# A change to a kernel

A Trainium2 kernel in Tile. Each change is traced through the code before it is run; then its result is given, and at the end why.

## The inputs

From the reference program:

~~~python
D_MODEL = 1024
BATCH = 1
SEQ = 256
DEPTH = 1
D_POOL = D_MODEL // 2
POOL_WINDOWS = (2, 4, 8, 16)
N_POOL_GROUPS = len(POOL_WINDOWS)
POOL_GROUP_DIM = D_POOL // N_POOL_GROUPS
V_HEAD_DIM = 64
N_HEADS = (D_MODEL // 2) // V_HEAD_DIM
D_ATTN = N_HEADS * V_HEAD_DIM
D_MIX = D_POOL + D_ATTN
QK_NOPE_DIM = 64
QK_ROPE_DIM = 32
QK_DIM = QK_NOPE_DIM + QK_ROPE_DIM
Q_LORA_RANK = D_MODEL // 4
KV_LORA_RANK = D_MODEL // 8
ROPE_THETA = 10000.0
Q_BLOCK = 128
D_IN_PROJ = D_POOL + Q_LORA_RANK + KV_LORA_RANK + QK_ROPE_DIM
N_EXPERTS = 32
TOP_K = 4
D_EXPERT = D_MODEL
SWIGLU_ALPHA = 1.702
SWIGLU_LIMIT = 7.0
MOE_BLOCK = 128
RMS_EPS = 1e-6
HEAD_DIM = 64
N_HEADS_2 = D_MODEL // HEAD_DIM
ML_HEADS = N_HEADS_2 // 4
FOX_HEADS = (N_HEADS_2 - ML_HEADS) // 2
MOBA_HEADS = N_HEADS_2 - ML_HEADS - FOX_HEADS
FOX_W = FOX_HEADS * HEAD_DIM
ML_W = ML_HEADS * HEAD_DIM
MOBA_W = MOBA_HEADS * HEAD_DIM
ML_CHUNK = 64
ML_CONV = 4
MOBA_BLOCK = 256
MOBA_TOPK = 3
ALIBI_MAX = 8.0
def setup_inputs(seed=0):
    out = dict(first_inputs(seed))
    for name, value in second_inputs(seed + 1).items():
        if name != "x":
            out[name + "_2"] = value
    return out
def setup_inputs(seed=0):
    import zlib
    import numpy as np
    out = dict(_drawn_inputs(seed))
    spreads = {}
    factors = {'b_gate_up': 8.0,
     'b_down': 8.0,
     'b_ada_2': 5.238,
     'norm1_g_2': 8.0,
     'norm2_g_2': 8.0,
     'fox_f_bias_2': 8.0,
     'fox_q_g_2': 8.0,
     'fox_k_g_2': 8.0,
     'ml_conv_b_2': 64.0,
     'ml_i_bias_2': 64.0,
     'ml_f_bias_2': 8.0,
     'ml_h_g_2': 53.041,
     'moba_q_g_2': 8.0,
     'moba_k_g_2': 8.0}
    for name, (base, spread) in spreads.items():
        noise = np.random.default_rng([zlib.crc32(name.encode()), seed]).standard_normal(out[name].shape)
        drawn = base * np.exp(spread * noise) if base else spread * noise
        out[name] = __import__('jax').numpy.asarray(drawn.astype(out[name].dtype))
    for name, factor in factors.items():
        out[name] = (out[name] * factor).astype(out[name].dtype)
    return out
~~~

## The kernel

This version passes the check below. Parts that the changes do not touch are left out, as marked.

~~~python
import math
from contextlib import contextmanager
import numpy as np
import concourse.bass as bass
import concourse.tile as tile
from concourse import mybir
from concourse._compat import with_exitstack
F32 = mybir.dt.float32
F32R = mybir.dt.float32r
BF = mybir.dt.bfloat16
I32 = mybir.dt.int32
U32 = mybir.dt.uint32
AF = mybir.ActivationFunctionType
OP = mybir.AluOpType
AX = mybir.AxisListType
PSUM = bass.MemoryType.PSUM
P = 128
T = 256
NT = 2
D = 1024
KD = 8
E = 32
CAP = 64
GRP = 4
OVF = 20
NH = 8
FOX, ML, MOBA = 6, 4, 6
FF = 2816
EPS = 1e-6
NEG = -1.0e30
MAGIC = 12582912.0
TWO_PI = 2.0 * math.pi
RING_W = 2048
KEPT = (0, 1, 2, 3, 4, 5, 8)
SPL = (6, 7, 12)
BIG = (10, 11)
YAT = 9
EXTRA = (16, 17, 18, 19, 20, 21) + BIG + (14, 15)
VECS = (("g_attn_norm", 8), ("g_q_a", 2), ("g_kv_a", 1), ("g_out_pool", 4), ("g_out_attn", 4), ("g_ffn_norm", 8),
        ("norm1_g_2", 8), ("norm2_g_2", 8), ("ml_conv_w_2", 16), ("ml_conv_b_2", 4), ("c_2", 8), ("ml_h_g_2", 2),
        ("b_ada_2", 48), ("fox_q_g_2", 1), ("fox_k_g_2", 1), ("moba_q_g_2", 1), ("moba_k_g_2", 1),
        ("g_final", 8), ("pool_scale", 4), ("b_pool", 4))
ROWS = ("b_router", "fox_f_bias_2", "ml_i_bias_2", "ml_f_bias_2")
COLS = {}
NVEC = 0
for _n, _c in VECS:
    COLS[_n] = NVEC
    NVEC += _c
def pack(inputs):
    arrays = {k: np.ascontiguousarray(v) for k, v in inputs.items()}
    cols = []
    for name, n in VECS:
        v = arrays.pop(name).reshape(-1)
        if v.size == 64:
            v = np.concatenate([v, v])
        cols.append(v.reshape(n, P).T)
    rows = np.concatenate([arrays.pop(name).reshape(1, -1) for name in ROWS], axis=1)
    cols.append(np.repeat(rows, P, axis=0))
    cols.append(np.ascontiguousarray(arrays.pop("positions").reshape(NT, P).T).view(np.float32))
    arrays["vecs"] = np.ascontiguousarray(np.concatenate(cols, axis=1))
    arrays["w_router"] = np.ascontiguousarray(arrays["w_router"].reshape(KD, P, E).transpose(1, 0, 2))
    bias = arrays["b_gate_up"].reshape(E, 2, 2, 512).transpose(2, 0, 1, 3)
    arrays["bias"] = np.ascontiguousarray(np.repeat(bias[:, None], 2, axis=1).reshape(P, 2, 512))
    def block(name, k, nk, o, n):
        w = arrays[name]
        w = w.reshape(-1, P, w.shape[-1])
        return w[k:k + nk, :, o:o + n].transpose(1, 0, 2)
    moe = np.empty((E, 6, P, 2 * RING_W), np.float32)
    wg, wd = arrays["w_gate_up"].reshape(E, 4, 2, P, 2 * D), arrays["w_down"].reshape(E, 2, 4, P, D)
    moe[:, :4] = wg.transpose(0, 1, 3, 2, 4).reshape(E, 4, P, 4 * D)
    moe[:, 4:] = wd.transpose(0, 1, 3, 2, 4).reshape(E, 2, P, 4 * D)
    rest = [block(*src).reshape(-1) for _, src in specs() if len(src) == 5 and src[0] != "moe"]
    for name in {src[0] for _, src in specs() if len(src) == 5 and src[0] != "moe"} | {"w_gate_up", "w_down"}:
        arrays.pop(name, None)
    arrays["moe"] = moe
    arrays["rest"] = np.concatenate(rest)
    return arrays
def specs():
    out = []
    def add(key, *src):
        out.append((key, src))
    for k, n in W_R:
        add(("w_r", k), "w_in", k, n, 512, 416)
    for k in range(0, KD, 4):
        add(("w_u", k), "w_in", k, 4, 0, 512)
    add("w_q_b", "w_q_b", 0, 2, 0, 768)
    add("w_kv_b", "w_kv_b", 0, 1, 0, 1024)
    nada = [0]
    def ada(n):
        for i in range(nada[0], nada[0] + n):
            o, m, k, j = ADA[i]
            add(("ada", i), "w_ada_2", k, j, o, m)
        nada[0] += n
    for g in HEAD:
        if g == "pool":
            add("w_pool", "w_pool", 0, 4, 0, P)
        elif g == "ada":
            ada(1)
        elif g < 2:
            add(("w_op", g), "w_out", 0, 4, g * 512, 512)
        else:
            add(("w_out", g), "w_out", g, 2, 0, 1024)
    def dn(e):
        n = 2 if e == E - 1 else 4
        for k in range(0, KD, n):
            add(("dn", e, k), "moe", e, 4 + k // 4, k % 4, n)
    for e in range(E):
        for k in range(0, KD, 2):
            add(("gu", e, k), "moe", e, k // 2, 0, 2)
            if (e, k) == BD_AT:
                add(("bd",), "b_down")
        if e and e != OVF + 1:
            dn(e - 1)
        if e in (OVF, E - 1):
            dn(e)
    off = {"fq": (0, 384), "fk": (384, 384), "fv": (768, 390), "mqk": (1158, 512), "mv": (1670, 256),
           "mo": (1926, 264), "bq": (2190, 384), "bk": (2574, 384), "bv": (2958, 384)}
    for g in PROJ:
        if isinstance(g, int):
            ada(g)
            continue
        h = int(g[-1])
        add((g[:-1], h), "w_in_2", 4 * h, 4, *off[g[:-1]])
    for k in range(0, KD, 2):
        add(("wo2", k), "w_out_2", k, 2, 0, 1024)
    ada(4)
    for b in range(FF // 256):
        add(("fg", b), "w_gate_up_2", 0, KD, b * 256, 256)
        add(("fu", b), "w_gate_up_2", 0, KD, FF + b * 256, 256)
        add(("fd", b), "w_down_2", 2 * b, 2, 0, 1024)
    return out
RS = -1.0 / 8192
PROJ = ('fv0', 3, 'fv1', 'mo0', 1, 'mo1', 1, 'fq0', 1, 'fq1', 'fk0', 'fk1', 1, 'mqk0', 1, 2, 'mqk1', 'mv0', 1, 'mv1',
        'bq0', 1, 'bq1', 'bk0', 'bk1', 'bv0', 'bv1')
ADA = [(0, 2048, k, 1) for k in range(8)] + [(2048, 2048, k, 1) for k in range(8)] + [
    (4096, 1024, k, 2) for k in range(0, 8, 2)] + [(5120, 1024, k, 2) for k in range(0, 8, 2)]
HEAD = ('ada', 'ada', 'ada', 'pool', 'ada', 'ada', 'ada', 'ada', 'ada', 0, 1, 4, 6)
W_R = ((0, 2), (2, 2), (4, 4))
WARM = (14, 24)
BD_AT = (9, 6)
MODE = "ddddpppp" "pppppppp" "ddpp" "pppp"
GRPS = (0, 8, 16, 20, 24)
STEPS = (3, 2, 0, 0)
ASTEP = 2
QSTEP = (0, 1)
ADAT = (10, 11, 13, 15, 15, 15, 16, 17, 18, 20, 20, 20, 20)
F1 = 2
HT = 3
W1 = (2, 0, 1, 1, 1, 1, 0, 0, 0)
W2 = (1, 1, 1, 1, 1, 1, 2, 2, 1, 1, 2, 1)
W3 = (2, 1, 2, 0, 1, 2, 2, 1, 2)
LAST = ('gu', 31, 4)
SCAT_AT, TURN_AT = 1, 5
class Net:
    def __init__(self, ctx, tc, a, out):
        self.tc, self.nc, self.a, self.out = tc, tc.nc, a, out
        self.const = ctx.enter_context(tc.tile_pool(name="const", bufs=1))
        self.ringp = ctx.enter_context(tc.tile_pool(name="ring", bufs=1))
        self.uid = 0
        self.space = [None] * 7
        self.phase(F32, 0, 1, 2, 3, 4)
        self.phase(F32R, 5)
        self.slots, self.held_by = sorted(KEPT + SPL + (YAT,)), {}
        self.kept = set(KEPT)
        self.turn = {"s": 0, "b": 0, "c": 0}
        self.ps = ctx.enter_context(tc.tile_pool(name="ps", bufs=4, space=PSUM))
        self.loads, self.tiles = [], {}
        self.issued = 0
    @contextmanager
    def ordered(self, *engines):
        bb = self.nc.cur_bb.bb
        n = len(bb.instructions)
        yield
        last = {}
        info = mybir.DependencyInfo(mybir.DependencyClass.NoSync, mybir.DependencyReason.DATA)
        for i in bb.instructions[n:]:
            if i.engine in engines:
                if i.engine in last:
                    self.tc.add_manual_dep(i, last[i.engine], info, reason="ordered")
                last[i.engine] = i.name
    def nm(self, s):
        self.uid += 1
        return f"{s}_{self.uid}"
    def tl(self, pool, shape, tag, bufs=1, dt=F32):
        return pool.tile(shape, dt, name=self.nm(tag), tag=tag, bufs=bufs)
    def acc(self):
        return self.ps.tile([P, 512], F32, name=self.nm("acc"), tag="acc", bufs=4)
    def tr(self):
        return self.ps.tile([P, 512], F32, name=self.nm("tr"), tag="tr", bufs=4)
    def plan(self, key, src, shape):
        self.loads.append((key, src, shape))
    def pick(self, n):
        free = [g for g in self.slots if self.issued < self.last or g in self.kept]
        if n == 1:
            return free[:1]
        for i, g in enumerate(free):
            if g ^ 1 in free[:i]:
                return [g & ~1, g | 1]
        return []
    def granule(self, g, n=1):
        return self.space[g // 2][:, g % 2 * RING_W:(g % 2 + n) * RING_W]
    def pump(self, upto=None):
        while self.issued < (upto or len(self.loads)):
            key, src, shape = self.loads[self.issued]
            n = 1
            for s in shape[1:]:
                n *= s
            got = self.pick(1 if n <= RING_W else 2)
            if not got:
                return
            for g in got:
                self.slots.remove(g)
            self.held_by[key] = got
            v = self.granule(got[0], len(got))[:shape[0], :n]
            if len(shape) == 3:
                v = v.rearrange("p (a b) -> p a b", a=shape[1])
            self.tc.keep_in_program_order(self.nc.sync.dma_start(v, src))
            self.tiles[key] = v
            self.issued += 1
    def phase(self, dt, *which):
        for i in which:
            self.space[i] = self.ringp.tile([P, RING_W * 2], dt, name=self.nm("ring"), tag=f"ring{i}", bufs=1)
    def next_of(self, tag, dt=F32R):
        i = self.turn[tag]
        self.turn[tag] = i + 1
        if tag == "c":
            return self.ringp.tile([P, RING_W], dt, name=self.nm("cols"), tag=f"cols{i % 2}", bufs=1)
        return self.granule((SPL if tag == "s" else BIG)[i % (3 if tag == "s" else 2)])
    def big(self, shape, dt, tag="b"):
        n = 1
        for d in shape[1:]:
            n *= d
        t = self.next_of(tag, dt)[:shape[0], :n]
        return t.rearrange("p (a b) -> p a b", a=shape[1])
    def deepen(self, ep):
        self.phase(F32, 5)
        self.slots.remove(12)
        self.space += [ep.tile([P, 2 * RING_W], F32, name=f"extra{i}") for i in range(4)]
        self.slots += EXTRA
        self.pump()
    def borrow(self, pool, dt):
        self.space[6] = pool.tile([P, RING_W], dt, name=self.nm("ring"))
    def chunk(self, key):
        return self.tiles[key]
    def release(self, key):
        self.slots += self.held_by.pop(key)
        self.pump()
    def table(self, i):
        nc = self.nc
        return nc.scalar.add_instruction(mybir.InstLoadActFuncSet(name=nc.get_next_instruction_name(),
                                                                  act_func_set_id=i, ins=[], outs=[]))
    def vcol(self, name, i=0, n=1):
        o = COLS[name] + i
        return self.vt[:, o:o + n]
    def mm(self, out, l, r, start, stop):
        self.nc.tensor.matmul(out, lhsT=l, rhs=r, start=start, stop=stop, skip_group_check=True)
    def mm3(self, out, l, r, start, stop):
        self.mm(out, l[0], r[0], start, False)
        self.mm(out, l[1], r[0], False, False)
        self.mm(out, l[0], r[1], False, stop)
    def pair(self, tag="s"):
        return self.next_of(tag)
# ... lines 263 to 276 left out
    def halves(self, w, t, pool=None):
        n = 1
        for d in w.shape[1:]:
            n *= d
        if pool is None:
            hi, lo = t[:, :n], t[:, RING_W // 2:RING_W // 2 + n]
        else:
            hi, lo = (self.tl(pool, [P, 1024], t, 3, F32R)[:, :n] for t in ("wh", "wl"))
        if len(w.shape) == 3:
            hi, lo = (t.rearrange("p (a b) -> p a b", a=w.shape[1]) for t in (hi, lo))
        return hi, lo
# ... lines 288 to 317 left out
    def meansq(self, dst, src, n, scratch):
        self.nc.scalar.activation(scratch, src, AF.Square, bias=0.0, scale=1.0 / math.sqrt(n), accum_out=dst)
    def warm(self, n):
        p = self.tr()
        for i in range(n):
            self.nc.tensor.transpose(p[:, :P], self.ident, self.ident)
    def rows_T(self, src, nk, k0, tt, hi, lo):
        nc = self.nc
        for g in range(0, nk, 4):
            p = self.tr()
            for j in range(4):
                nc.tensor.transpose(p[:, j * P:(j + 1) * P], src[:, (g + j) * P:(g + j + 1) * P], self.ident)
            t = p.rearrange("p (a b) -> p a b", a=4)
            dh, dl = (d[:, k0 + g:k0 + g + 4, tt * P:(tt + 1) * P] for d in (hi, lo))
            nc.scalar.copy(dh, t)
            nc.vector.tensor_tensor(dl, t, dh, op=OP.subtract)
    def plan_loads(self):
        a, at = self.a, 0
# ... lines 336 to 354 left out
    def constants(self):
        nc, a, c = self.nc, self.a, self.const
        self.eps = c.tile([P, 1], F32, name="eps")
        nc.vector.memset(self.eps, EPS)
        self.table(6)
        self.x = c.tile([P, NT, D], F32, name="x")
# ... lines 361 to 364 left out
        self.vt = c.tile([P, NVEC + 46 + NT], F32, name="vt")
# ... lines 366 to 368 left out
        self.ident = c.tile([P, P], F32, name="ident")
# ... lines 370 to 372 left out
    def constants2(self, hp):
        nc, a, c = self.nc, self.a, self.const
        self.dist = ji = c.tile([P, T], F32, name="ji")
# ... lines 376 to 378 left out
        self.tri = c.tile([P, P], F32, name="tri")
        nc.vector.tensor_scalar(self.tri, ji[:, :P], 0.0, None, op0=OP.is_ge)
        self.stri = c.tile([P, P], F32, name="stri")
        nc.vector.tensor_scalar(self.stri, ji[:, :P], 0.0, None, op0=OP.is_gt)
        self.ones = c.tile([P, P], F32, name="ones")
        nc.vector.memset(self.ones, 1.0)
        self.mask = c.tile([P, T], F32, name="mask")
# ... lines 386 to 388 left out
        self.iota_e = c.tile([P, E], F32, name="iota_e")
        nc.gpsimd.iota(self.iota_e, pattern=[[1, E]], base=0, channel_multiplier=0, allow_small_or_imprecise_dtypes=True)
        self.iota_c = c.tile([P, CAP], F32, name="iota_c")
# ... lines 392 to 394 left out
        self.bgu = c.tile([P, 2, 512], F32R, name="bgu")
        self.selb = c.tile([P, 2, E], F32, name="selb")
    def constants3(self):
        nc = self.nc
        nc.gpsimd.tensor_tensor(self.wrt, self.wrt, self.vcol("g_ffn_norm", 0, KD)[:, :, None].to_broadcast([P, KD, E]),
                                op=OP.mult)
        nc.gpsimd.memset(self.selb, 0.0)
        for q in range(4):
            r = slice(32 * q, 32 * q + 32)
            nc.gpsimd.tensor_copy(self.selb[r, q // 2, :], self.ident[r, r])
# ... lines 405 to 502 left out
    def head(self):
        nc, c = self.nc, self.const
        tl = self.tl
        with self.tc.tile_pool(name="hp", bufs=1, reuse_waits="tile") as hp:
# ... lines 507 to 514 left out
            ET = mybir.EngineType
# ... lines 516 to 530 left out
            H = lambda k, tt: (Hh[:, k, tt * P:(tt + 1) * P], Hl[:, k, tt * P:(tt + 1) * P])
# ... lines 532 to 611 left out
            def scores(h, p):
                self.mm(p[:, 0:P], qT[:, h, 0:P], kT[:, h, 0:P], True, True)
                self.mm(p[:, P:384], qT[:, h, P:T], kT[:, h, :], True, True)
            def finish(h, p, r):
                i = h // 2
                ya = tl(hp, [P, NT, P], "ya", 2)
                nc.vector.tensor_tensor(ya.rearrange("p t (h d) -> p t h d", h=2), p, r, op=OP.mult)
                late.append((i, ya))
            def flush():
                while late:
                    i, ya = late.pop()
                    q = self.tr()
                    for tt in range(NT):
                        nc.tensor.transpose(q[:, tt * P:(tt + 1) * P], ya[:, tt, :], self.ident)
                    nc.scalar.copy(Mh[:, 4 + i, :], q[:, :T])
                    nc.vector.tensor_tensor(Ml[:, 4 + i, :], q[:, :T], Mh[:, 4 + i, :], op=OP.subtract)
                    for tt in range(NT):
                        self.meansq(mq[:, tt, i:i + 1], ya[:, tt, :], 512, scr[:, tt * P:(tt + 1) * P])
            def wsplit(k, n):
                if k < 4:
                    return self.split(self.chunk(("w_op", n))[:, k:k + 2, :], hp, self.vcol("g_out_pool", k, 2))
                w = self.chunk(("w_out", k))[:, :, n * 512:(n + 1) * 512]
                return self.split(w, hp, self.vcol("g_out_attn", k - 4, 2))
            def wmm(p, w, k, tt, k0):
                for j in range(2):
                    l = (Mh[:, k + j, tt * P:(tt + 1) * P], Ml[:, k + j, tt * P:(tt + 1) * P])
                    self.mm3(p, l, (w[0][:, j], w[1][:, j]), k + j == k0, k + j == k0 + 3)
            def wadd(p, r, tt, n):
                d = self.x[:, tt, n * 512:(n + 1) * 512]
                nc.vector.scalar_tensor_tensor(d, p, r[:, tt:tt + 1], d, op0=OP.mult, op1=OP.add)
            def inv(ms, tag):
                r = self.rsqrt_act(hp, ms, tag, NT)
                nc.vector.tensor_scalar(r, r, -0.5, None, op0=OP.mult)
                return r
# ... lines 646 to 756 left out
    def ada_setup(self):
        nc, c = self.nc, self.const
        self.cs = c.tile([P, KD], F32, name="cs")
        v = self.vcol("c_2", 0, KD)
        nc.scalar.activation(self.cs, v, AF.Exp, bias=0.0, scale=-1.0)
        nc.vector.tensor_scalar(self.cs, self.cs, 1.0, None, op0=OP.add)
        nc.vector.reciprocal(self.cs, self.cs)
        nc.vector.tensor_tensor(self.cs, self.cs, v, op=OP.mult)
        self.mod = c.tile([P, 48], F32, name="mod")
        self.adan, self.aacc = 0, None
        self.mr = c.tile([P, 512], F32, name="mr")
# ... lines 768 to 807 left out
    def ada_to(self, n):
        self.ada_step(n - self.adan)
    def ada_finish(self, o, m):
        nc = self.nc
        n = m // 512
        p = self.tr()
        for i in range(4):
            nc.tensor.transpose(p[:, i * P:(i + 1) * P], self.mr[:, i * P:(i + 1) * P], self.ident)
        p = p.rearrange("p (i j x) -> p i j x", i=4, j=4)[:, :, :, 0]
        c = o // P
        d = self.mod[:, c:c + 4 * n].rearrange("p (j i) -> p i j", i=4)
        nc.vector.tensor_tensor(d, p[:, :, :n], self.vcol("b_ada_2", c, 4 * n).rearrange("p (j i) -> p i j", i=4), op=OP.add)
        if n < 4:
            nc.vector.tensor_tensor(d, p[:, :, n:], d, op=OP.add)
    def late_constants(self):
        nc, c = self.nc, self.const
        self.ada_finish(0, 2048)
        self.A1 = c.tile([P, KD], F32, name="A1")
        nc.vector.scalar_tensor_tensor(self.A1, self.mod[:, 8:16], 1.0, self.vcol("norm1_g_2", 0, KD), op0=OP.add,
                                       op1=OP.mult)
        self.qg = c.tile([P, 2], F32, name="qg")
        for i, n in enumerate(("fox", "moba")):
            nc.vector.scalar_tensor_tensor(self.qg[:, i:i + 1], self.vcol(n + "_q_g_2"), 0.125 * RS * RS,
                                           self.vcol(n + "_k_g_2"), op0=OP.mult, op1=OP.mult)
    def rowbc(self, dst, colsl, scale=1.0):
        nc = self.nc
        for n in range(2):
            p = self.tr()
            for j in range(4):
                k = n * 4 + j
                self.mm(p[:, j * P:(j + 1) * P], colsl[:, k:k + 1].to_broadcast([P, P]), self.ident, True, True)
            nc.scalar.activation(dst[:, n * 512:(n + 1) * 512], p, AF.Copy, scale=scale)
    def route_tiles(self, hp):
        tl = self.tl
        self.rt = [tl(self.const, [P, NT, n], t) for n, t in ((E, "lg"), (8, "v8"))]
        self.rt += [tl(hp, [P, NT, 8], "i8", 1, U32), tl(hp, [P, NT, 8], "if8")]
        self.hs = tl(hp, [P, NT, 2], "hs")
        self.hT = [tl(hp, [P, 4, T], "hT")]
        for t, n in (("msf", 1), ("raf", 1), ("rbf", 1), ("rao", NT), ("rbo", NT)):
            tl(hp, [P, n], t, 2)
    def route_setup(self, hp):
        c, tl = self.const, self.tl
        self.hh = self.big([P, NT, D], F32R, "c")
        self.hl = self.big([P, NT, D], F32R, "c")
        self.hT.append(tl(hp, [P, 1024], "wh", 3).rearrange("p (a b) -> p a b", a=4))
        self.lp = self.tr()
        self.G, self.rk, self.sel = (c.tile([P, NT, E], F32, name=n) for n in ("G", "rk", "sel"))
        self.rf = c.tile([P, NT], F32, name="rf")
# ... lines 856 to 869 left out
    def route_split(self, tt, n):
        nc = self.nc
        sl = slice(n * 512, (n + 1) * 512)
        x = self.x[:, tt, sl]
        hi = nc.scalar.copy(self.hh[:, tt, sl], x)
        lo = nc.vector.tensor_tensor(self.hl[:, tt, sl], x, self.hh[:, tt, sl], op=OP.subtract)
        if n:
            self.tc.keep_in_program_order(hi)
            self.tc.keep_in_program_order(lo)
# ... lines 879 to 904 left out
    def gate_values(self, mp):
        nc, sel = self.nc, self.sel
        lg, v8 = self.rt[:2]
        ex = self.tl(mp, [P, NT, E], "ex")
        nv = self.tl(mp, [P, NT], "nv")
        gs = self.tl(mp, [P, NT], "gs")
        keep = self.tc.keep_in_program_order
        keep(nc.vector.tensor_scalar(nv, v8[:, :, 0], -1.0, None, op0=OP.mult))
        for tt in range(NT):
            keep(nc.scalar.activation(ex[:, tt, :], lg[:, tt, :], AF.Exp, bias=nv[:, tt:tt + 1], scale=1.0))
        for tt in range(NT):
            keep(nc.vector.scalar_tensor_tensor(ex[:, tt, :], ex[:, tt, :], 1.0, sel[:, tt, :], op0=OP.mult, op1=OP.mult,
                                                accum_out=gs[:, tt:tt + 1]))
        nc.vector.reciprocal(gs, gs)
        for tt in range(NT):
            nc.vector.tensor_scalar(self.G[:, tt, :], ex[:, tt, :], gs[:, tt:tt + 1], None, op0=OP.mult)
    def counts(self, mp):
        nc = self.nc
        p = self.tr()
        for tt in range(NT):
            self.mm(p[:, 0:E], self.ones, self.sel[:, tt, :], tt == 0, tt == 1)
        cm = self.tl(mp, [P, 1], "cm")
        nc.vector.tensor_reduce(out=cm, in_=p[:, 0:E], axis=AX.X, op=OP.max)
        self.cmax = mp.tile([P, 1], I32, name="cmax")
        nc.vector.tensor_copy(self.cmax, cm)
        self.cnt = mp.tile([P, E], I32, name="cnt")
        nc.vector.tensor_copy(self.cnt, p[:, 0:E])
        self.Go = mp.tile([P, NT, E], F32, name="Go")
        nc.vector.scalar_tensor_tensor(self.Go, self.rk, float(CAP) + 0.5, self.G, op0=OP.is_gt, op1=OP.mult)
    def moe(self):
        nc, c, tl = self.nc, self.const, self.tl
        with self.tc.tile_pool(name="mp", bufs=1, reuse_waits="tile") as mp, \
                self.tc.tile_pool(name="ep", bufs=1, side="right", reuse_waits="tile") as ep:
            self.deepen(ep)
            xg, ST, pend = {}, {}, {}
            PM = {}
            acts, turned = {}, {}
            def select(g):
                e0 = g * GRP
                Pm = tl(mp, [P, NT, GRP, CAP], "Pm", 1, F32R)
                for tt in range(NT):
                    nc.vector.tensor_tensor(Pm[:, tt], self.rk[:, tt, e0:e0 + GRP][:, :, None].to_broadcast([P, GRP, CAP]),
                                            self.iota_c[:, None, :].to_broadcast([P, GRP, CAP]), op=OP.is_equal)
                PM[g] = Pm
            def scale(g):
                rg = tl(mp, [P, GRP * CAP], "rg")
                p = self.tr()
                for tt in range(NT):
                    self.mm(p[:, :256], self.rf[:, tt:tt + 1].to_broadcast([P, P]),
                            PM[g][:, tt].rearrange("p a b -> p (a b)").bitcast(F32), tt == 0, tt == 1)
                nc.scalar.copy(rg, p[:, :256])
                return rg
            def part(g, p, k, i):
                src = (self.hh, self.hl)[i]
                for j in range(2):
                    for tt in range(NT):
                        self.mm(p[:, j * 256:(j + 1) * 256], src[:, tt, (k + j) * P:(k + j + 1) * P],
                                PM[g][:, tt].rearrange("p a b -> p (a b)"), i + j + tt == 0, i == 1 and tt == 1)
            def evac(g, p, k, rg):
                x = tl(mp, [P, 2, GRP * CAP], "xg", 4)
                for j in range(2):
                    nc.vector.scalar_tensor_tensor(x[:, j, :], p[:, j * 256:(j + 1) * 256], self.vcol("g_ffn_norm", k + j), rg,
                                                   op0=OP.mult, op1=OP.mult)
                xg[g, k] = x
            def gather(g, rg, k):
                p = self.tr()
                part(g, p, k, 0)
                part(g, p, k, 1)
                evac(g, p, k, rg)
            def gather_first():
                select(0)
                self.route_split(1, 1)
                ps = [self.tr(), self.tr(), self.acc(), self.acc()]
                for k in range(0, KD, 2):
                    part(0, ps[k // 2], k, 0)
                rg = scale(0)
                for k in range(0, KD, 2):
                    part(0, ps[k // 2], k, 1)
                    evac(0, ps[k // 2], k, rg)
                self.gate_values(mp)
            def scat_T(g):
                s_ = tl(mp, [P, GRP, T], "ST", 1, F32R)
                for e in range(0, GRP, 2):
                    p = self.tr()
                    for j in range(2):
                        for tt in range(NT):
                            for s in range(2):
                                self.mm(p[64 * s:64 * s + 64, j * T + tt * P:j * T + (tt + 1) * P],
                                        PM[g][:, tt, e + j].bitcast(F32), self.ident, True, True)
                    nc.vector.tensor_copy(s_[:, e:e + 2, :], p.rearrange("p (a b) -> p a b", a=2))
                ST[g] = s_
            def gate_up(e, rg, hooks):
                g, i = divmod(e, GRP)
                pg, pu = self.acc(), self.acc()
                sb = tl(mp, [P, 2, CAP], "sb", 2, F32R)
                nc.gpsimd.tensor_copy(sb, self.selb[:, :, e:e + 1].to_broadcast([P, 2, CAP]))
                for h, d in enumerate((pg, pu)):
                    self.mm(d, sb.rearrange("p a b -> p (a b)"), self.bgu[:, h, :], True, False)
                for k in range(KD):
                    w = self.chunk(("gu", e, k - k % 2))[:, k % 2]
                    for d, o in ((pg, 0), (pu, 1024)):
                        for s in range(2):
                            nc.tensor.matmul(d[64 * s:64 * s + 64, :], lhsT=xg[g, k - k % 2][:, k % 2, i * CAP:(i + 1) * CAP],
                                             rhs=w[:, o + s * 512:o + (s + 1) * 512], start=False, stop=k == KD - 1,
                                             skip_group_check=True)
                    if k % 2:
                        self.release(("gu", e, k - 1))
                    if rg is not None and k % 2:
                        gather(g + 1, rg, k - 1)
                    if k in hooks:
                        hooks[k]()
                acts[e] = self.swiglu(mp, pg, pu)
            def turn(e):
                act = acts.pop(e)
                p = self.tr()
                for j in range(4):
                    nc.tensor.transpose(p[:, j * P:(j + 1) * P], act[:, j * P:(j + 1) * P], self.ident)
                aT = turned[e] = tl(mp, [P, 4, P], "aT", 1)
                nc.scalar.activation(aT.rearrange("p a b -> p (a b)"), p, AF.Copy, scale=0.5)
                if e == E - 1:
                    self.tc.keep_in_program_order(self.table(6))
            def down(e):
                aT = turned.pop(e)
                pd = self.tr()
                n = 2 if e == E - 1 else 4
                for k in range(KD):
                    w = self.chunk(("dn", e, k - k % n))
                    for s in range(2):
                        nc.tensor.matmul(pd[64 * s:64 * s + 64, :], lhsT=aT[:, k % 4, (k // 4) * 64:(k // 4) * 64 + 64],
                                         rhs=w[:, k % n, s * 512:(s + 1) * 512], start=k == 0, stop=k == KD - 1,
                                         skip_group_check=True)
                    if k % n == n - 1 and (e, k) != (OVF, KD - 1):
                        self.release(("dn", e, k + 1 - n))
                yh, yl = tl(mp, [P, 512], "gc", 1, F32R), tl(mp, [P, 512], "uc", 1, F32R)
                i = nc.scalar.copy(yh, pd)
                j = nc.vector.tensor_tensor(yl, pd, yh, op=OP.subtract)
                if e == E - 1:
                    keep = self.tc.keep_in_program_order
                    keep(i)
                    keep(j)
                    self.phase(F32R, 3, 5)
                    w = self.chunk(("fv", 0))
                    self.pre = [(w[:, 2 * q:2 * q + 2, :], *self.halves(w[:, 2 * q:2 * q + 2, :], self.pair("bs"[q])))
                                for q in range(2)]
                    for w, hi, lo in self.pre:
                        keep(nc.scalar.copy(hi, w))
                pend[e] = yh, yl
            def scatter(e):
                g, i = divmod(e, GRP)
                ys = pend.pop(e)
                for tt in range(NT):
                    for s in range(2):
                        p = self.tr()
                        for j in range(2):
                            ins = nc.tensor.matmul(p, lhsT=ST[g][64 * s:64 * s + 64, i, tt * P:(tt + 1) * P],
                                                   rhs=ys[j][64 * s:64 * s + 64, :], start=j == 0, stop=j == 1)
                            self.tc.keep_in_program_order(ins)
                        d = self.x[:, tt, s * 512:(s + 1) * 512]
                        ins = nc.vector.scalar_tensor_tensor(d, p, self.G[:, tt, e:e + 1], d, op0=OP.mult, op1=OP.add)
                        if e == E - 1:
                            self.tc.keep_in_program_order(ins)
            def b_down():
                GT = tl(mp, [E, T], "Pm")
                p = self.tr()
                for tt in range(NT):
                    nc.tensor.transpose(p[:E, tt * P:(tt + 1) * P], self.G[:, tt, :], self.ident)
                nc.vector.tensor_copy(GT, p[:E, :T])
                for tt in range(NT):
                    for n in range(2):
                        p = self.tr()
                        i = nc.tensor.matmul(p, lhsT=GT[:, tt * P:(tt + 1) * P], rhs=self.chunk(("bd",))[:, n * 512:(n + 1) * 512], start=True,
                                             stop=True)
                        self.tc.keep_in_program_order(i)
                        d = self.x[:, tt, n * 512:(n + 1) * 512]
                        nc.vector.tensor_tensor(d, p, d, op=OP.add)
                self.release(("bd",))
            gather_first()
            rg = None
            for e in range(E):
                hooks = {}
                if e - 2 in pend:
                    hooks[SCAT_AT] = lambda e=e: scatter(e - 2)
                if e - 1 in acts:
                    hooks[TURN_AT] = lambda e=e: turn(e - 1)
                gate_up(e, rg, hooks)
                rg = None
                if e - 1 in turned:
                    down(e - 1)
                if e == 0:
                    self.counts(mp)
                    self.late_constants()
                if e % GRP == 1 and e // GRP not in ST:
                    scat_T(e // GRP)
                if e == BD_AT[0]:
                    b_down()
                if e % GRP == GRP - 2 and e // GRP + 1 < E // GRP:
                    select(e // GRP + 1)
                    rg = scale(e // GRP + 1)
                if e in (OVF, E - 1):
                    turn(e)
                    scatter(e - 1)
                    if e // GRP not in ST:
                        scat_T(e // GRP)
                    down(e)
                if e == OVF:
                    scatter(e)
                    self.overflow(mp, self.granule(self.held_by["dn", e, 4][0], 2))
                    self.release(("dn", e, 4))
                if e == E - 3:
                    self.gF = self.big([P, 1, D], F32, "c")[:, 0]
                    self.rowbc(self.gF, self.vcol("g_final", 0, KD))
            self.y = self.granule(YAT).rearrange("p (a b) -> p a b", a=NT)
            self.s = self.const.tile([P, NT, 4], F32, name="sz")
            scr = tl(mp, [P, D], "sg", 1, BF)
            def sums(tt, h):
                x, y, s = self.x, self.y, self.s[:, tt]
                sl = slice(h * 512, (h + 1) * 512)
                (nc.vector if tt else nc.gpsimd).tensor_tensor(y[:, tt, sl], x[:, tt, sl], self.gF[:, sl], op=OP.mult)
                if tt and h:
                    nc.vector.tensor_tensor_reduce(out=scr[:, sl], in0=x[:, tt, sl], in1=x[:, tt, sl], scale=1.0 / D,
                                                   scalar=0.0, op0=OP.mult, op1=OP.add, accum_out=s[:, h:h + 1])
                else:
                    self.meansq(s[:, h:h + 1], x[:, tt, sl], D, scr[:, sl])
                self.meansq(s[:, 2 + h:3 + h], y[:, tt, sl], D, scr[:, sl])
            scatter(E - 1)
            for tt in range(NT):
                for h in range(2):
                    sums(tt, h)
    def swiglu(self, mp, pg, pu):
        nc = self.nc
        gc = mp.tile([P, 512], F32, name=self.nm("gc"), tag="gc", bufs=1)
        sg = mp.tile([P, 512], F32, name=self.nm("sg"), tag="sg", bufs=1)
        uc = mp.tile([P, 512], F32, name=self.nm("uc"), tag="uc", bufs=1)
        nc.vector.tensor_scalar(gc, pg, 7.0, None, op0=OP.min)
        nc.scalar.activation(sg, gc, AF.Tanh, scale=0.851)
        nc.vector.tensor_scalar(uc, pu, 7.0, -7.0, op0=OP.min, op1=OP.max)
        nc.vector.scalar_tensor_tensor(uc, uc, 1.0, gc, op0=OP.add, op1=OP.mult)
        nc.vector.scalar_tensor_tensor(sg, sg, 1.0, uc, op0=OP.add, op1=OP.mult)
        return sg
    def overflow(self, mp, room):
        nc, tc, a = self.nc, self.tc, self.a
        wm = a["moe"]
        bg = a["b_gate_up"].rearrange("l e n -> (l e) n")
        def piece(src):
            w = mp.tile([P, 512], F32, name=self.nm("ow"), tag="Pm", bufs=1)
            nc.sync.dma_start(w, src)
            return w
        def expert(e, tt, hT):
            pd = [self.acc(), self.acc()]
            for n in range(2):
                ps = [self.acc(), self.acc()]
                for k in range(KD):
                    for i in range(2):
                        c = i * 1024 + n * 512
                        o = k % 2 * 2048 + c
                        w = piece(wm[bass.ds(e, 1), k // 2, :, o:o + 512].rearrange("o p n -> p (o n)"))
                        self.mm(ps[i], hT[:, k, :], w, k == 0, k == KD - 1)
                gu = []
                for i in range(2):
                    c = i * 1024 + n * 512
                    b = room[:, 1024 + 512 * i:1536 + 512 * i]
                    nc.sync.dma_start(b, bg[bass.ds(e, 1), c:c + 512].to_broadcast([P, 512]))
                    nc.vector.tensor_tensor(b, ps[i], b, op=OP.add)
                    gu.append(b)
                act = self.swiglu(mp, gu[0], gu[1])
                p = self.tr()
                for j in range(4):
                    nc.tensor.transpose(p[:, j * P:(j + 1) * P], act[:, j * P:(j + 1) * P], self.ident)
                aT = mp.tile([P, 4, P], F32, name=self.nm("oT"), tag="aT", bufs=1)
                nc.scalar.activation(aT.rearrange("p a b -> p (a b)"), p, AF.Copy, scale=0.5)
                for k in range(4):
                    for i in range(2):
                        c = k * 1024 + i * 512
                        w = piece(wm[bass.ds(e, 1), 4 + n, :, c:c + 512].rearrange("o p n -> p (o n)"))
                        self.mm(pd[i], aT[:, k, :], w, n + k == 0, n == 1 and k == 3)
            for i in range(2):
                d = self.x[:, tt, i * 512:(i + 1) * 512]
                nc.vector.scalar_tensor_tensor(d, pd[i], self.Go[:, tt, bass.ds(e, 1)], d, op0=OP.mult, op1=OP.add)
        m = nc.values_load(self.cmax[0:1, 0:1], min_val=0, max_val=T)
        with tc.If(m > CAP):
            for tt in range(NT):
                hT = room[:, :1024].rearrange("p (a b) -> p a b", a=KD)
                for g in range(0, KD, 4):
                    h = room[:, 2048:2560]
                    sl = slice(g * P, g * P + 512)
                    nc.vector.tensor_tensor(h, self.hh[:, tt, sl], self.hl[:, tt, sl], op=OP.add)
                    nc.vector.tensor_scalar(h, h, self.rf[:, tt:tt + 1], None, op0=OP.mult)
                    p = self.tr()
                    for j in range(4):
                        nc.tensor.transpose(p[:, j * P:(j + 1) * P], h[:, j * P:(j + 1) * P], self.ident)
                    nc.vector.tensor_tensor(hT[:, g:g + 4, :], p.rearrange("p (a b) -> p a b", a=4),
                                            self.vcol("g_ffn_norm", g, 4)[:, :, None].to_broadcast([P, 4, P]), op=OP.mult)
                with tc.For_i(0, E, 1) as e:
                    n = nc.values_load(self.cnt[0:1, bass.ds(e, 1)], min_val=0, max_val=T)
                    with tc.If(n > CAP):
                        expert(e, tt, hT)
    def rsqrt_neg2(self, pool, v, n, tag):
        nc = self.nc
        r = self.tl(pool, [P, n], "ra" + tag)
        t = self.tl(pool, [P, n], "rb" + tag)
        nc.scalar.activation(r, v, AF.Ln, bias=0.0, scale=1.0)
        nc.scalar.activation(r, r, AF.Exp, bias=0.0, scale=-0.5)
        nc.vector.tensor_tensor(t, r, r, op=OP.mult)
        nc.vector.tensor_tensor(t, t, v, op=OP.mult)
        nc.vector.scalar_tensor_tensor(t, t, 3.0, r, op0=OP.subtract, op1=OP.mult)
        return t
    def row_scale(self, bp, r):
        nc = self.nc
        p = self.tr()
        for tt in range(NT):
            i = nc.tensor.matmul(p[:, tt * P:(tt + 1) * P], lhsT=r[:, tt:tt + 1].to_broadcast([P, P]), rhs=self.ident,
                                 start=True, stop=True)
            self.tc.keep_in_program_order(i)
        t = self.tl(bp, [P, T], "rw")
        nc.scalar.activation(t, p[:, :T], AF.Copy, scale=-0.5)
        return t
    def columns(self, x):
        ps = []
        for k in range(0, KD, 2):
            p = self.acc().rearrange("p (a b) -> p a b", a=2)
            for j in range(2):
                for tt in range(NT):
                    self.nc.tensor.transpose(p[:, j, tt * P:(tt + 1) * P], x[:, tt, (k + j) * P:(k + j + 1) * P], self.ident)
            ps.append(p)
        return ps
    def modulate(self, bp, ps, Xh, Xl, A, sh, r, then=None):
        nc = self.nc
        for k in range(0, KD, 2):
            t = self.tl(bp, [P, 2, T], "ht", 2)
            for j in range(2):
                c = k + j
                nc.vector.scalar_tensor_tensor(t[:, j], ps[k // 2][:, j], A[:, c:c + 1], r, op0=OP.mult, op1=OP.mult)
                nc.scalar.activation(Xh[:, c, :], t[:, j], AF.Identity, bias=sh[:, c:c + 1], scale=1.0)
                nc.vector.scalar_tensor_tensor(Xl[:, c, :], t[:, j], sh[:, c:c + 1], Xh[:, c, :], op0=OP.add, op1=OP.subtract)
            if then and k == 0:
                then()
    def block2(self):
        nc, x, tl = self.nc, self.x, self.tl
        with self.tc.tile_pool(name="bp", bufs=1, reuse_waits="tile") as bp:
            self.borrow(bp, F32R)
            s, y = self.s, self.y
            v = tl(bp, [P, NT, 2], "vz")
            self.adat = iter(ADAT + (20,) * 20)
            self.g1 = []
            ps = self.columns(y)
            self.ada_to(next(self.adat))
            nc.vector.tensor_tensor(v, s[:, :, 0:4:2], s[:, :, 1:4:2], op=OP.add)
            nc.vector.tensor_scalar(v[:, :, 0], v[:, :, 0], EPS, None, op0=OP.add)
            nc.vector.scalar_tensor_tensor(v[:, :, 1], v[:, :, 0], EPS, v[:, :, 1], op0=OP.mult, op1=OP.add)
            r = self.rsqrt_neg2(bp, v.rearrange("p a b -> p (a b)"), 2 * NT, "z").rearrange("p (a b) -> p a b", a=NT)
            low = lambda w, hi, lo: self.tc.keep_in_program_order(nc.vector.tensor_tensor(lo, w, hi, op=OP.subtract))
            low(*self.pre[0])
            rw = self.row_scale(bp, r[:, :, 1])
            self.ada_to(next(self.adat))
            r1 = tl(bp, [P, NT], "r1")
            nc.vector.tensor_scalar(r1, r[:, :, 0], -0.5, None, op0=OP.mult)
            Xh = self.big([P, KD, T], F32R, "c")
            Xl = self.big([P, KD, T], F32R, "c")
            self.modulate(bp, ps, Xh, Xl, self.A1, self.mod[:, 0:8], rw, lambda: low(*self.pre[1]))
            self.pre = [t[1:] for t in self.pre]
            def rescale():
                for tt in range(NT):
                    i = nc.scalar.activation(x[:, tt, :], y[:, tt, :], AF.Copy, scale=r1[:, tt:tt + 1])
                    self.tc.keep_in_program_order(i)
            g2 = self.tl(bp, [P, D], "g2")
            self.mixer(bp, Xh, Xl, g2, rescale)
            Xh = self.big([P, KD, T], F32R, "c")
            Xl = self.big([P, KD, T], F32R, "c")
            A2 = self.tl(bp, [P, KD], "A2")
            nc.vector.scalar_tensor_tensor(A2, self.mod[:, 32:40], 1.0, self.vcol("norm2_g_2", 0, KD), op0=OP.add,
                                           op1=OP.mult)
            scr = tl(bp, [P, D], "scr", 1, BF)
            s = tl(bp, [P, NT, 2], "vy")
            v = tl(bp, [P, NT], "vx")
            for tt in range(NT):
                for h in range(2):
                    self.meansq(s[:, tt, h:h + 1], x[:, tt, h * 512:(h + 1) * 512], D, scr[:, :512])
            ps = self.columns(x)
            self.ada_to(22)
            nc.vector.scalar_tensor_tensor(v, s[:, :, 0], EPS, s[:, :, 1], op0=OP.add, op1=OP.add)
            rw = self.row_scale(bp, self.rsqrt_neg2(bp, v, NT, "y"))
            self.ada_to(24)
            self.modulate(bp, ps, Xh, Xl, A2, self.mod[:, 24:32], rw)
            self.ffn(bp, Xh, Xl, g2)
    def mixer(self, bp, Xh, Xl, g2, rescale):
        nc, x = self.nc, self.x
        def tl(shape, tag, bufs=1, dt=F32):
            return self.tl(bp, shape, tag, bufs, dt)
        def proj(name, n, p):
            for h in range(2):
                w = self.chunk((name, h))
                for q in range(2):
                    s = self.pre.pop(0) if self.pre else self.split(w[:, 2 * q:2 * q + 2, :])
                    for kk in range(2):
                        k = 4 * h + 2 * q + kk
                        for tt in range(NT):
                            l = (Xh[:, k, tt * P:(tt + 1) * P], Xl[:, k, tt * P:(tt + 1) * P])
                            self.mm3(p[tt][:, :n], l, (s[0][:, kk, :], s[1][:, kk, :]), k == 0, k == KD - 1)
                    if q:
                        self.release((name, h))
                    yield
        def xs(name, n):
            p = [self.acc(), self.acc()]
            for _ in proj(name, n, p):
                pass
            return p
        def take(gen, n):
            for _ in range(n):
                next(gen, None)
# ... lines 1314 to 1324 left out
            def transposed():
                for tt in range(NT):
                    q = self.tr()
                    for j in range(3):
                        nc.tensor.transpose(q[:, j * P:(j + 1) * P], sq[:, tt, j * P:(j + 1) * P], self.ident)
                    qv = q[:, :384].rearrange("p (a b) -> p a b", a=3)
                    if gain is None:
                        nc.scalar.copy(out[:, :, tt * P:(tt + 1) * P], qv)
                    else:
                        nc.scalar.activation(out[:, :, tt * P:(tt + 1) * P], qv, AF.Copy, scale=gain)
# ... lines 1335 to 1337 left out
        def to_Y(k, y, gain=None):
            p = self.tr()
            for tt in range(NT):
                nc.tensor.transpose(p[:, tt * P:(tt + 1) * P], y[:, tt, :], self.ident)
            if gain is not None:
                t = tl([P, T], "yt", 2)
                nc.vector.tensor_scalar(t, p[:, :T], gain, None, op0=OP.mult)
            else:
                t = p[:, :T]
            nc.scalar.copy(Yh[:, k, :], t)
            nc.vector.tensor_tensor(Yl[:, k, :], t, Yh[:, k, :], op=OP.subtract)
# ... lines 1349 to 1356 left out
        def p_fv():
            p = xs("fv", 390)
            for tt in range(NT):
                nc.scalar.copy(fv[:, tt, :], p[tt][:, :384])
                nc.vector.tensor_tensor(z[:, tt, 0:6], p[tt][:, 384:390], self.rv[:, 32:38], op=OP.add)
        def p_mo():
            p = xs("mo", 264)
            for tt in range(NT):
                nc.scalar.activation(mo[:, tt, :], p[tt][:, 8:264], AF.Tanh, scale=0.5)
                nc.vector.tensor_tensor(it[:, tt, :], p[tt][:, 0:4], self.rv[:, 38:42], op=OP.add)
                nc.vector.tensor_tensor(z[:, tt, 6:10], p[tt][:, 4:8], self.rv[:, 42:46], op=OP.add)
# ... lines 1368 to 1403 left out
        def qkmm(p, qT, kT, pr, b, last):
            q, k = qT[b:b + 64, pr], kT[b:b + 64, pr]
            self.mm(p[:, 0:P], q[:, 0:P], k[:, 0:P], True, last)
            self.mm(p[:, P:384], q[:, P:T], k, False, last)
        def add_row(p, i, start):
            self.mm(p[:, 0:384], sel[:, i:i + 1].to_broadcast([20, P]), rT, start, True)
        def fin(k0):
            def f(h, p):
                k = k0 + h // 2
                nc.scalar.copy(Yh[:, k, :], p)
                nc.vector.tensor_tensor(Yl[:, k, :], p, Yh[:, k, :], op=OP.subtract)
            return f
# ... lines 1416 to 1419 left out
        def fox(point):
            def scores(h, p):
                qkmm(p, qT0, kT0, h // 2, (h % 2) * 64, False)
                add_row(p, h, False)
            self.attention(bp, FOX, scores, lambda h: self.mask, lambda h, kt: fv[:, kt, h * 64:(h + 1) * 64], 1.0, fin(0),
                           self.tr, point, True)
# ... lines 1426 to 1516 left out
        def moba(point):
            self.attention(bp, MOBA, lambda h, p: qkmm(p, qT1, kT1, h // 2, (h % 2) * 64, True), lambda h: al[0][:, h, :],
                           lambda h, kt: bv[:, kt, h * 64:(h + 1) * 64], 1.0, fin(5), self.tr, point, True)
        def fill1():
            yield from conv()
            p = [self.acc(), self.acc()]
            yield from proj("mv", 256, p)
            for tt in range(NT):
                nc.scalar.copy(mv[:, tt, :], p[tt][:, :256])
        def fill2():
            t = None
            for name, dst, gain in (("bq", qT1, self.qg[:, 1:2]), ("bk", kT1, None), ("bv", None, None)):
                p = [self.acc(), self.acc()]
                for i, _ in enumerate(proj(name, 384, p)):
                    if i == HT and t:
                        t()
                    yield
                if dst is not None:
                    t = heads(p, dst, gain)
            for tt in range(NT):
                nc.scalar.copy(bv[:, tt, :], p[tt][:, :384])
        al = []
        def slopes(n):
            if not al:
                al.append(tl([P, MOBA, T], "al"))
            for h in range(n, n + 2):
                i = nc.vector.scalar_tensor_tensor(al[0][:, h, :], self.dist, 2.0 ** (-8.0 * (h + 1) / MOBA), self.mask,
                                                   op0=OP.mult, op1=OP.add)
                self.tc.keep_in_program_order(i)
# ... lines 1546 to 1548 left out
            def prepare(k):
                ws[k] = self.split(self.chunk(("wo2", k - k % 2))[:, k % 2, :])
            def early(q):
                w = self.chunk(("fg", 0))
                self.pre.append(self.split(w[:, 4 * q:4 * q + 4, :], pin=True))
            def part(k, tt, n, last):
                l = (Yh[:, k, tt * P:(tt + 1) * P], Yl[:, k, tt * P:(tt + 1) * P])
                self.mm3(po[tt][n], l, [t[:, n * 512:(n + 1) * 512] for t in ws[k]], k == 0, last)
            def add(tt, n):
                d = self.x[:, tt, n * 512:(n + 1) * 512]
                t = tl([P, 512], "sq", 2)
                keep = self.tc.keep_in_program_order
                keep(nc.vector.tensor_tensor(t, po[tt][n], self.g1[0][:, n * 512:(n + 1) * 512], op=OP.mult))
                keep(nc.vector.tensor_tensor(d, t, d, op=OP.add))
# ... lines 1563 to 1587 left out
        def ada():
            self.ada_to(next(self.adat))
            if self.adan >= 16 and not self.g1:
                self.g1.append(tl([P, D], "q4", 3))
                self.ada_finish(2048, 2048)
                self.rowbc(self.g1[0], self.mod[:, 16:24])
        def flush():
            for f in late:
                f()
            late.clear()
# ... lines 1598 to 1612 left out
        def b1(h, c):
            if c == 0:
                flush()
            take(f1, W1[h // 2 * 3 + c])
            if c == 2:
                ada()
        def b2(h, c):
            if c == 0:
                flush()
                if h < 3:
                    slopes(2 * h)
            take(f2, W2[h * 3 + c])
            if c == 2:
                ada()
        def b3(h, c):
            if h and c == 0:
                flush()
            take(f3, W3[h // 2 * 3 + c])
            if h == 0 and c == 2:
                flush()
# ... lines 1633 to 1674 left out
        def down(b):
            w = self.chunk(("fd", b))
            ah, al = act.pop(b)
            ws = []
            for j in range(2):
                ws.append(self.split(w[:, j, :]))
            for tt in range(NT):
                for n in range(2):
                    for j in range(2):
                        self.mm3(po[tt][n], (ah[:, j, tt * P:(tt + 1) * P], al[:, j, tt * P:(tt + 1) * P]),
                                 [t[:, n * 512:(n + 1) * 512] for t in ws[j]], b == 0 and j == 0, b == nb - 1 and j == 1)
            self.release(("fd", b))
# ... lines 1687 to 1703 left out
def build(ctx, tc, a, out):
    n = Net(ctx, tc, a, out)
    n.plan_loads()
    n.last = [l[0] for l in n.loads].index(LAST)
    n.constants()
    n.head()
    n.moe()
    n.block2()
_OUTS = [((1, 256, 1024), "float32")]
def kernel(**inputs):
# ... lines 1714 to 1720 left out
    for name, a in pack(inputs).items():
        arrays[f"in_{name}_dram"] = a
        args[name] = nc.dram_tensor(f"in_{name}_dram", a.shape, _mybir.dt.from_np(a.dtype), kind="ExternalInput").ap()
    shape, dtype = _OUTS[0]
    out = nc.dram_tensor("out_0_dram", shape, _mybir.dt.from_np(_np.dtype(dtype)), kind="ExternalOutput").ap()
# ... lines 1726 to 1730 left out
~~~

## The check

Each version is built for the chip and then run in the instruction-level simulator with its race detector on. The run must end, and the outputs must be finite and agree with the reference within bounds. A version can fail by a data race, a semaphore race, a deadlock, NaN or inf, wrong values, a read of memory that it has not written, or a refusal by the build. The simulator fills memory that was never written with NaN and refuses most reads of bytes that still belong to an earlier tile. Tile gives a tile its slot at its first write; tiles of one tag take their slots in the order in which the code first writes them, while other ready work may be reordered; a deadlock over slots is found when the kernel is built.

## Change 1, to the kernel above

~~~diff
--- before.py
+++ after.py
@@ -22,7 +22,7 @@
 E = 32
 CAP = 64
 GRP = 4
-OVF = 20
+OVF = 30
 NH = 8
 FOX, ML, MOBA = 6, 4, 6
 FF = 2816
@@ -1102,7 +1102,8 @@
                     rg = scale(e // GRP + 1)
                 if e in (OVF, E - 1):
                     turn(e)
-                    scatter(e - 1)
+                    if e - 1 in pend:
+                        scatter(e - 1)
                     if e // GRP not in ST:
                         scat_T(e // GRP)
                     down(e)
@@ -1110,7 +1111,7 @@
                     scatter(e)
                     self.overflow(mp, self.granule(self.held_by["dn", e, 4][0], 2))
                     self.release(("dn", e, 4))
-                if e == E - 3:
+                if e == OVF:
                     self.gF = self.big([P, 1, D], F32, "c")[:, 0]
                     self.rowbc(self.gF, self.vcol("g_final", 0, KD))
             self.y = self.granule(YAT).rearrange("p (a b) -> p a b", a=NT)
~~~

### Trace

1. The diff by hunk.
 - `OVF = 20` becomes 30. It feeds `specs()` (order of `dn` loads), the `(OVF, KD - 1)` test in `down`, and `overflow`'s place.
 - `scatter(e - 1)` is guarded by `if e - 1 in pend`. It touches `pend`, `ST`, `tr` banks and `self.x`.
 - The `gF` block moves from e = 29 to e = 30, after `overflow`. It touches tag `cols0` and `tr`.

2. Load order. `if e and e != OVF + 1: dn(e - 1)` and `if e in (OVF, E - 1): dn(e)`. At e = 21, `dn(20)` is now added normally. At e = 30 come gu 30, dn 29, dn 30. At e = 31 come gu 31, then no dn 30, then dn 31 in four pieces. Each expert's `dn` appears exactly once, in consumption order. `moe` is excluded from `rest`, so the packed offsets do not move. `plan_loads` is partly left out; the verdict does not rest on it.

3. Can a `chunk` be asked for before `pump` issued it? From `LAST` (gu 31, 4) on, only `KEPT` granules serve while `moe` runs. Before k = 4 of `gate_up(31)`, gu 30, dn 29, dn 30, gu 31/0 and gu 31/2 have all been released, the held dn 30/4 included. A kept pair is therefore free at the latest then. The same holds for gu 31/6 after 31/4 is released. dn 31 and `fv0` (4 × 390 = 1560) are single granules. Previously dn 30 needed kept pairs after `LAST`; now it does not. No stall.

4. Trip e = 30. Hooks: `scatter(28)`, `turn(29)`; then `swiglu(30)`, `down(29)`, `turn(30)`, `scatter(29)` (29 is in `pend`), `down(30)`, `scatter(30)`, `overflow`. `ST[7]` was made at e = 29, because 29 % 4 = 1 and `scatter(27)` had already read `ST[6]`. One-slot tags: `aT` of 29 is read by `down(29)` before `turn(30)` writes anew; `gc`/`uc` of 29 are read by `scatter(29)` before `down(30)` writes them. Each old tile has its last reader before the next first write.

5. Trip e = 31. `pend` lacks 29 and `acts` lacks 30, so there are no hooks, and `turned` lacks 30. After `turn(31)`, 30 is not in `pend`: `scatter(30)` already popped it. Unguarded, `pend.pop(30)` would raise a KeyError; the new guard skips it. `down(31)` and the final `scatter(31)` follow. Every expert from 0 to 31 scatters once. At e = 21 and 22 the ordinary hooks now serve 19 and 20, and `scat_T(5)` runs at 21 by the `e % GRP == 1` line.

6. Does `overflow` overwrite a live `Pm`? `piece` takes tag `Pm`. `PM[7]` was selected at e = 26, gathered during e = 27 and last read by `scat_T(7)` at 29. At e = 30, `e % GRP == GRP - 2` holds, but 7 + 1 < 8 is false, so no new selection is pending and `rg` stays None. `expert` holds `pd` (two) plus `ps` (two) of four `acc` slots; `swiglu(30)` has read `pg` and `pu`. Its `gc`, `uc`, `sg` and `aT` tiles come after `scatter(30)` and `down(30)` have read theirs. `xg` for group 7, still needed by 31, is not touched.

7. The room is `held_by["dn", 30, 4]`. For e = 30, n = 4, so the key exists and holds a pair; `(e, k) != (OVF, KD - 1)` keeps it unreleased until after `overflow`. Any later load into those granules is traced after that.

8. Is `hh` still alive at e = 30? "c" turns 2 and 3 gave `hh` cols0 and `hl` cols1; `gF` is turn 4 and takes cols0. At its former place, e = 29, it would have replaced `hh` before `overflow` read `self.hh[:, tt, sl]`. Now the block stands after the call, and its first write, `rowbc`'s activation, follows the last `hh` read. `Xh` then takes cols1 and `Xl` cols0, after `sums` has read `gF`. `cnt`, `cmax`, `Go` and `rf` were written near the start and are not rewritten in the printed lines.

9. `self.phase(F32R, 3, 5)` in `down(31)` retires rings 3 and 5. Loads from `LAST` on never sit there, and the room, wherever it lies, was last used at e = 30. `self.y` on granule 9 is likewise outside the kept set at this point.

10. Values. `overflow` adds `Go` rows to `self.x`, a sum whose place among the experts changes only rounding. The router copy it reads is unchanged.

11. Weighing. No printed line yields a fault. The riskiest access is `overflow`'s late read of `hh`, closed by moving `gF` to `if e == OVF:` below the call. The forecast is a pass; the left-out `plan_loads` is the residual doubt.

Verdict before the run: it passes the check (chance of passing: 88 in 100).

### Result

The version passed the check.

## Why change 1 passed

A near version deadlocked:

~~~text
DeadlockException: Deadlock detected!
Tile cols_774_4730 (needed by I-4736, InstActivation from kernel.py::839) is waiting for a slot of tag 'cols0' of pool 'ring' (bufs=1); all of that tag's slots are held by cols_191_1088.
Tile tr_805_4915 (needed by I-4912, BassTileConditionalBlock from kernel.py::1185) is waiting for a slot of tag 'tr' of pool 'ps' (bufs=4); only 2 of that tag's slots are held (by tr_775_4731, tr_776_4737), but this control-flow block can't start until as many are free as its body uses.
If the tiles on a line above must be live at the same time, raise bufs= for their tag or give some of them another tag.
  line 1727, in kernel: with _tile.TileContext(nc) as tc:
~~~

From that version to this one:

~~~diff
--- before.py
+++ after.py
@@ -1112,5 +1112,5 @@
                     self.overflow(mp, self.granule(self.held_by["dn", e, 4][0], 2))
                     self.release(("dn", e, 4))
-                if e == E - 3:
+                if e == OVF:
                     self.gF = self.big([P, 1, D], F32, "c")[:, 0]
                     self.rowbc(self.gF, self.vcol("g_final", 0, KD))
~~~

With `OVF = 30`, `overflow` runs at e = 30 and reads `self.hh[:, tt, sl]`, so `hh` must keep its ring slot until then. The easiest place to break is `self.gF = self.big([P, 1, D], F32, "c")[:, 0]`, which takes a slot of the same one-slot tag. The changed line `if e == OVF:` puts `gF` and `rowbc` below the `overflow` call, so `hh`'s last reader comes first.

The near version kept `if e == E - 3:`, that is e = 29, one trip before the block. Its message shows `cols_774_4730`, needed by an `InstActivation` (likely `rowbc`'s), waiting for `cols0`, held by `cols_191_1088` (likely `hh`). `rowbc` had meanwhile taken `tr_775_4731` and `tr_776_4737`, which its activations must read before they are freed. The conditional block (likely `tc.If(m > CAP)`) could not start with only two of four `tr` slots free. So `gF` waits for `hh`, `hh` for the block, and the block for `rowbc`. That this block needs all the `tr` slots its body uses free at the start comes from the message.

The kernel before the change also has `if e == E - 3:`; there `OVF = 20` put `overflow` nine trips earlier. The second guard, `if e - 1 in pend:`, keeps e = 31 from popping expert 30 a second time.

On a chip. No chip run of this version is shown, and a pass in the simulator leaves that open.

The trace in hindsight. The forecast was right. Step 8 decided it: `hh` must outlive `overflow`, and `gF` now follows the call.

Step 8 is false where it says the former place "would have replaced `hh` before `overflow` read" it. The near run shows no replacement: `gF` waits for the slot, and the build deadlocks. Step 1 named `tr` beside `gF`, but no later step traced those slots, which are half of the cycle.

Step 8's turns 2 and 3 for `hh` and `hl` rest on left-out lines that took tag "c" earlier. The message confirms only that the waiting tile and the held one share `cols0`. Step 8's claim about `rf` rests partly on left-out `route` lines. The doubt over `plan_loads` is settled for this build by the pass.

To carry over. When a conditional block that reads a tile is moved later, check that the next tile of that one-slot tag is first written after the block, and that its producer does not meanwhile hold slots of a tag the block's body needs.
